# A change to a kernel

A Trainium2 kernel in raw Bass. Each change is traced through the code before it is run; then its result is given, and at the end why.

## The inputs

From the reference program:

~~~python
D_MODEL = 1024
BATCH = 1
SEQ = 2048
DEPTH = 1
CHUNK = 64
PLE_DIM = 256
CONV_DIM = 512
CONV_WIDTH = 31
N_HEADS = 8
N_KV_HEADS = 2
HEAD_DIM = 64
ATTN_DIM = N_HEADS * HEAD_DIM
KV_DIM = N_KV_HEADS * HEAD_DIM
GROUP = N_HEADS // N_KV_HEADS
WINDOW = 128
WINDOW_CHUNKS = WINDOW // CHUNK
ROPE_THETA = 10000.0
D_FF = 2816
FFN_CONV_WIDTH = 3
N_BRANCHES = 2
EPS = 1e-6
IN_DIM = 2 * CONV_DIM + ATTN_DIM + 2 * KV_DIM + N_BRANCHES * D_MODEL
kernel_name = "hybrid_conformer_swa_sink_gated_block"
_drawn_inputs = setup_inputs
def setup_inputs(seed: int = 0) -> dict:
    key = jax.random.key(seed)
    ks = jax.random.split(key, 24)
    L, D = DEPTH, D_MODEL
    gain = lambda k, n: 1.0 + _normal(k, (L, n), 0.05)
    return {
        "x": _normal(ks[0], (BATCH, SEQ, D), 1.0),
        "p": _normal(ks[1], (DEPTH, BATCH, SEQ, PLE_DIM), 1.0),
        "positions": (jnp.arange(SEQ, dtype=jnp.int32)[None, :]
                      + jax.random.randint(ks[2], (BATCH, 1), 0, 1024, dtype=jnp.int32)),
        "g_pre_mix": gain(ks[3], D),
        "w_in": _normal(ks[4], (L, D, IN_DIM), D ** -0.5),
        "conv_dw_w": _normal(ks[5], (L, CONV_WIDTH, CONV_DIM), CONV_WIDTH ** -0.5),
        "conv_dw_b": _normal(ks[6], (L, CONV_DIM), 0.02),
        "conv_ln_g": gain(ks[7], CONV_DIM),
        "conv_ln_b": _normal(ks[8], (L, CONV_DIM), 0.02),
        "w_conv_out": _normal(ks[9], (L, CONV_DIM, D), CONV_DIM ** -0.5),
        "attn_sinks": _normal(ks[10], (L, N_HEADS), 1.0),
        "w_attn_out": _normal(ks[11], (L, ATTN_DIM, D), ATTN_DIM ** -0.5),
        "w_out": _normal(ks[12], (L, D, D), D ** -0.5),
        "g_post_mix": gain(ks[13], D),
        "g_pre_ffn": gain(ks[14], D),
        "w_up": _normal(ks[15], (L, D, 2 * D_FF), D ** -0.5),
        "ffn_dw_w": _normal(ks[16], (L, FFN_CONV_WIDTH, D_FF), FFN_CONV_WIDTH ** -0.5),
        "ffn_dw_b": _normal(ks[17], (L, D_FF), 0.02),
        "w_down": _normal(ks[18], (L, D_FF, D), D_FF ** -0.5),
        "g_post_ffn": gain(ks[19], D),
        "w_ple": _normal(ks[20], (L, PLE_DIM, D), PLE_DIM ** -0.5),
        "w_ple_gate": _normal(ks[21], (L, D, D), D ** -0.5),
    }
def setup_inputs(seed=0):
    import zlib
    import numpy as np
    out = dict(_drawn_inputs(seed))
    spreads = {}
    factors = {'conv_ln_b': 3.695, 'attn_sinks': 8.0, 'ffn_dw_b': 5.066}
    for name, (base, spread) in spreads.items():
        noise = np.random.default_rng([zlib.crc32(name.encode()), seed]).standard_normal(out[name].shape)
        drawn = base * np.exp(spread * noise) if base else spread * noise
        out[name] = __import__('jax').numpy.asarray(drawn.astype(out[name].dtype))
    for name, factor in factors.items():
        out[name] = (out[name] * factor).astype(out[name].dtype)
    return out
~~~

## The kernel

This version passes the check below. Parts that the changes do not touch are left out, as marked.

~~~python
from contextlib import ExitStack
import numpy as np
import concourse.bass as bass
from concourse import mybir
F32 = mybir.dt.float32
F32R = mybir.dt.float32r
I32 = mybir.dt.int32
ALU = mybir.AluOpType
ACT = mybir.ActivationFunctionType
AX = mybir.AxisListType
ds = bass.ds
P = 128
# ... lines 13 to 25 left out
CH = 64
# ... lines 27 to 29 left out
FB = (0, 8, 16, NF)
# ... lines 31 to 33 left out
EPS = 1e-6
SCALE = HD ** -0.5
SLOTS = 3
B_GLU = 0
B_QKV = B_GLU + 2 * NC
B_GA = B_QKV + PAIRS + 2
B_MRG = B_GA + KD_
B_WO = B_MRG + 2 * KD_
B_UP = [0, 0, 0]
B_DN = [0, 0, 0]
_at = B_WO + KD_
for _q in range(3):
    _n = FB[_q + 1] - FB[_q]
    B_UP[_q], B_DN[_q] = _at, _at + 2 * _n
    _at += 2 * _n + _n * KD_ // 8
B_WP = _at
B_PG = B_WP + NP * KD_ // 8
NB = B_PG + KD_
assert NB == 122
GB_BLOCK = [B_MRG + i for i in (0, 1, 3, 5, 8, 9, 12, 13)]
AT_BLOCK = [B_MRG + i for i in (2, 6, 10, 14)]
CV_BLOCK = [B_MRG + i for i in (4, 7, 11, 15)]
FIRST_MERGE = [b for i in range(4) for b in (GB_BLOCK[2 * i], GB_BLOCK[2 * i + 1], AT_BLOCK[i])] + CV_BLOCK
def block_order():
    order = [(0, b) for b in range(B_GLU, B_GA)]
    for c in range(CHUNKS):
        order += [(c, b) for b in range(B_GA, B_MRG)]
        order += [(c, b) for b in (FIRST_MERGE if c == 0 else range(B_MRG, B_WO))]
        order += [(c, b) for b in range(B_WO, B_UP[0])]
        if c + 1 == CHUNKS:
            order.append((c, B_WP))
        if c + 1 < CHUNKS:
            order += [(c + 1, b) for b in range(B_GLU, B_QKV)]
        for q in range(3):
            ahead = 2 if q < 2 else 0
            order += [(c, b) for b in range(B_UP[q] + (2 if q else 0), B_DN[q])]
            order += [(c, B_DN[q] + FN + b) for b in range(ahead)]
            if c + 1 < CHUNKS and q == 2:
                order.append((c + 1, B_QKV))
            order += [(c, b) for b in range(B_DN[q], B_UP[q + 1] if q < 2 else B_WP)]
        if c + 1 < CHUNKS:
            order += [(c + 1, b) for b in range(B_QKV + 1, B_GA)]
        order += [(c, b) for b in range(B_WP + (c + 1 == CHUNKS), NB)]
    return order
ORDER = block_order()
PLACE = {cb: n for n, cb in enumerate(ORDER)}
FRESH = []
LOADED = []
STORED = []
_seen, _loads, _stores = set(), [0] * SLOTS, [0] * SLOTS
_count = 0
for _n, (_c, _b) in enumerate(ORDER):
    _fresh = _b not in _seen
# ... lines 87 to 94 stand in the diff
COLS = {}
def _col(name, n):
    COLS[name] = sum(w for _, w in COLS.values()), n
for _name, _n in (("g_pre_mix", KD_), ("conv_w", NC * TAPS), ("conv_b", NC), ("ln_g", NC), ("ln_b", NC),
                  ("g_post_mix", KD_), ("g_pre_ffn", KD_), ("ffn_w", NF * 3), ("ffn_b", NF), ("g_post_ffn", KD_),
                  ("sinks", 2 * PAIRS), ("inv_freq", 1), ("sin_sign", 1), ("eps", 1)):
    _col(_name, _n)
NCOL = sum(w for _, w in COLS.values())
X, LN, POST, PRE, PF = range(5)
def norm_order():
    order = [(X, 0), (LN, 0)]
    for c in range(CHUNKS):
        if c + 1 < CHUNKS:
            order.append((X, c + 1))
        order += [(POST, c), (PRE, c)]
        if c + 1 < CHUNKS:
            order.append((LN, c + 1))
        order.append((PF, c))
    return order
SUM_AT = {key: n for n, key in enumerate(norm_order())}
def summed_in_parts(key):
    return key[1] > (key[0] == X) if key[0] in (X, LN) else key[1] + 1 < CHUNKS
PART_AT = {key: n for n, key in enumerate(key for key in norm_order() if summed_in_parts(key))}
LAST_DIRECT = (X, 0), (POST, CHUNKS - 1), (PF, CHUNKS - 1)
SQ_AT = {}
_count = 0
for _key in SUM_AT:
    SQ_AT[_key] = _count
    _count += NC if _key[0] == LN else KD_
TWO_PI = 2 * np.pi
C1 = 6.28125
C2 = float(np.floor((TWO_PI - C1) * 2 ** 20) / 2 ** 20)
C3 = float(np.float32(TWO_PI - C1 - C2))
MAGIC = 1.5 * 2 ** 23
PI_IN = 3.1415925
def build_kernel(nc, x, p, positions, weights, columns, identity, split_weights, out):
    with ExitStack() as ctx:
        top = [(nc.sbuf_base + 63) // 64 * 64]
        def region(nbytes):
            at = top[0]
            top[0] += (nbytes + 63) // 64 * 64
            assert top[0] <= nc.sbuf_usable_end, top[0]
            return at
        def sb(name, shape, dt, at=None):
# ... lines 139 to 148 stand in the diff
        ca_hi = sb("ca_hi", [P, KD_, T], F32R, at)
        ca_lo = sb("ca_lo", [P, KD_, T], F32R, at + 16 * K)
        f_hi = sb("f_hi", [P, FN, T], F32R, at)
        f_lo = sb("f_lo", [P, FN, T], F32R, at + 16 * K)
        ple_first = sb("ple_first", [P, 6, T], F32, at + 16 * K)
        ple_rest = sb("ple_rest", [P, 2, T], F32, at + 8 * K)
        at = region(32 * K)
        y_hi = sb("y_hi", [P, KD_, T], F32R, at)
        y_lo = sb("y_lo", [P, KD_, T], F32R, at + 16 * K)
        h = sb("h", [P, KD_, T], F32)
        at = region(16 * K)
        gate_a = sb("gate_a", [P, KD_, T], F32, at)
        acc = sb("acc", [P, KD_, T], F32, at)
        at = region(4 * (NC * (HALO + T) + NC * T))
        conv_in = sb("conv_in", [P, NC, HALO + T], F32, at)
        conv_acc = sb("conv_acc", [P, NC, T], F32, at + 4 * NC * (HALO + T))
        x_in = sb("x_in", [P, KD_, T], F32, at)
        ple_last = sb("ple_last", [P, KD_, T], F32, at)
        conv_halo = sb("conv_halo", [P, NC, HALO], F32)
        ffn_halo = sb("ffn_halo", [P, NF, 2], F32)
        ffn_edge = sb("ffn_edge", [P, NF, 2], F32)
        ffn_et = sb("ffn_et", [P, NF], F32)
        kT = sb("kT", [P, CH + T], F32)
        v_odd = sb("v_odd", [P, TT, P], F32)
        v_even = sb("v_even", [P, TT + 1, P], F32)
        at = region(2 * K)
        v_feat = sb("v_feat", [P, T], F32, at)
        r_last = sb("r_last", [P, T], F32, at)
        at = region(8 * K)
        q_block = sb("q_block", [P, SUB, PAIRS, CH], F32, at)
        g_conv = sb("g_conv", [P, 2, T], F32, at)
        g_act = sb("g_act", [P, 2, T], F32, at + 4 * K)
        gate_b = sb("gate_b", [P, 2, T], F32, at)
        part_a = sb("part_a", [P, 2, T], F32, at + 4 * K)
        at = region(4 * K)
        sin_t = sb("sin_t", [P, T], F32, at)
        cos_t = sb("cos_t", [P, T], F32, at + 2 * K)
        trig = sb("trig", [P, 2, T], F32, at)
        at = region(4 * K)
        rope_a = sb("rope_a", [P, 2, T], F32, at)
        f_tmp = sb("f_tmp", [P, 2, T], F32, at)
        prob = sb("prob", [P, 2, PAIRS, P], F32, at)
        part_b = sb("part_b", [P, 2, T], F32, at)
        glu_sg = sb("glu_sg", [P, 2, T], F32, at)
        ple_sg = sb("ple_sg", [P, 2, T], F32, at)
        at = region(4 * K)
        rope_b = sb("rope_b", [P, 2, T], F32, at)
        probT = sb("probT", [P, 2, PAIRS, P], F32, at)
        y_tmp = sb("y_tmp", [P, 2, T], F32, at)
        ple_t = sb("ple_t", [P, 2, T], F32, at)
        at = region(6 * K)
        angle = sb("angle", [P, T], F32, at)
        turns = sb("turns", [P, T], F32, at + 2 * K)
        pos_i = sb("pos_i", [P, T], I32, at + 4 * K)
        at = region(4 * K)
# ... lines 204 to 208 left out
        at = region(2 * K)
# ... lines 210 to 220 left out
        at = region(32 * 7)
# ... lines 222 to 228 left out
        ps = ctx.enter_context(nc.psum_tensor("ps", [P, 8, T], F32))
# ... lines 230 to 243 left out
        def column(name, i=0):
            first, n = COLS[name]
            return col[:, first + i:first + i + 1]
        def column_range(name):
            first, n = COLS[name]
            return col[:, first:first + n]
# ... lines 250 to 253 left out
        def sum_bank(kind, c):
            return BC if kind != X else 6 if c == 1 else XS
# ... lines 256 to 267 left out
            return AT_BANK if c == 0 and i % 2 else CV_BANK
        def ple_bank(c, j):
            return ((1, 6) if c + 1 < CHUNKS else (6, 4))[j % 2]
        def ple_tile(c, j):
            return ple_last[:, j] if c + 1 == CHUNKS else ple_first[:, j] if j < 6 else ple_rest[:, j - 6]
        def dn_done(q, j):
            return B_DN[q] + ((FB[q + 1] - FB[q]) * (j + 1) - 1) // 8
        def up_done(t, half):
            return up_block(1) + 1 if t < 2 else up_block(t) + half
        ident_loaded = sem("ident_loaded")
        const_loaded, xh_loaded, pos_loaded, p_loaded, out_stored = map(
            sem, ("const_loaded", "xh_loaded", "pos_loaded", "p_loaded", "out_stored"))
        x_loaded = [sem(f"x_loaded_{t}") for t in range(TT)]
        w_loaded = [sem(f"w_loaded_{i}") for i in range(SLOTS)]
        w_stored = [sem(f"w_stored_{i}") for i in range(SLOTS)]
        setup = sem("setup")
        block_done = sem("block_done")
        w_hi_ready = sem("w_hi_ready")
        w_lo_ready = sem("w_lo_ready")
        u_scaled, u_hi_ready, u_lo_ready = map(sem, ("u_scaled", "u_hi_ready", "u_lo_ready"))
        row_root, row_square, row_step, bc_ready, s_hi_ready, s_lo_ready = map(
            sem, ("row_root", "row_square", "row_step", "bc_ready", "s_hi_ready", "s_lo_ready"))
        sq_ready, ss_added, ss_zeroed, ssum_done = map(sem, ("sq_ready", "ss_added", "ss_zeroed", "ssum_done"))
        trig_step, trig_ready, trig_done = map(sem, ("trig_step", "trig_ready", "trig_done"))
        glu_sig, glu_done, halo_in, halo_out, conv_tap = map(sem, ("glu_sig", "glu_done", "halo_in", "halo_out", "conv_tap"))
        rope_swapped, rope_step, rope_done, k_halo, v_out, vt_done, v_step, v_ready = map(
            sem, ("rope_swapped", "rope_step", "rope_done", "k_halo", "v_out", "vt_done", "v_step", "v_ready"))
        qk_done, sm_step, sm_ready, exp_done, pn_step, pn_ready, t_done, pt_ready, \
            pv_done, ao_hi, ao_lo, gate_a_ready = map(sem, (
                "qk_done", "sm_step", "sm_ready", "exp_done", "pn_step", "pn_ready",
                "t_done", "pt_ready", "pv_done", "ao_hi", "ao_lo", "gate_a_ready"))
        ln_summed, mean_ready, ln_centred, ln_scaled, silu_ready, c_hi, c_lo = map(
            sem, ("ln_summed", "mean_ready", "ln_centred", "ln_scaled", "silu_ready", "c_hi", "c_lo"))
        gate_b_ready, part_a_ready, merged, yt_ready, y_hi_ready, y_lo_ready, y2_out = map(
            sem, ("gate_b_ready", "part_a_ready", "merged", "yt_ready", "y_hi_ready", "y_lo_ready", "y2_out"))
        mid_step, h_mid, u2_ready, u2_hi, u2_lo = map(sem, ("mid_step", "h_mid", "u2_ready", "u2_hi", "u2_lo"))
        r_ready, gate_scaled, val_scaled = map(sem, ("r_ready", "gate_scaled", "val_scaled"))
        halo_kept, edge_step, edge_ready, tap0_ready, tap1_done, conv3_done, gelu_ready, ft_ready, f_hi_ready, f_lo_ready = map(
            sem, ("halo_kept", "edge_step", "edge_ready", "tap0_ready", "tap1_done", "conv3_done", "gelu_ready", "ft_ready",
                  "f_hi_ready", "f_lo_ready"))
        dn_first, dn_acc, dn_tile, p_hi, p_lo = map(
            sem, ("dn_first", "dn_acc", "dn_tile", "p_hi", "p_lo"))
        h3_step, h3_mid, h3_hi, h3_lo, ple_done, ple_out, ple_sig, ple_mul, out_ready = map(
            sem, ("h3_step", "h3_mid", "h3_hi", "h3_lo", "ple_done", "ple_out", "ple_sig", "ple_mul", "out_ready"))
        SETUPS = 7
        ones_rounded = sem("ones_rounded")
        block = ctx.enter_context(nc.Block())
        @block.sync
        def _(sp):
            sp.dma_start(col[:, :], columns).then_inc(const_loaded, 16)
            def load_x(c, k):
                sp.dma_start(x_in[:, 2 * k:2 * k + 2], x[c, :, 2 * k:2 * k + 2]).then_inc(x_loaded[k], 16)
            def load_h(c, k):
# ... lines 321 to 326 stand in the diff
                if n >= SLOTS:
                    sp.wait_ge(block_done, n - SLOTS + 1)
# ... lines 329 to 348 stand in the diff
            for n in range(len(ORDER)):
                c, b = ORDER[n]
                if n >= SLOTS and FRESH[n - (SLOTS - 1)]:
                    store_block(n - (SLOTS - 1))
                rows_with = (AT_BLOCK[3], CV_BLOCK[0], CV_BLOCK[1], CV_BLOCK[2]) if c == 0 else range(B_MRG + 9, B_MRG + 9 + TT)
                if c + 1 < CHUNKS and b in rows_with:
                    sp.wait_ge(silu_ready, (c + 1) * NC)
                    load_x(c + 1, rows_with.index(b))
                if 0 <= n - PLACE[0, B_WO + KD_ - 1] < TT:
                    sp.wait_ge(y_lo_ready, KD_)
                    load_h(0, n - PLACE[0, B_WO + KD_ - 1])
                if c and 0 <= b - (B_MRG + 2) < TT:
                    sp.wait_ge(out_stored, c * 16 * KD_)
                    load_h(c, b - (B_MRG + 2))
                if c + 1 == CHUNKS and b == B_WO:
                    sp.wait_ge(c_lo, CHUNKS * NC)
                    sp.dma_start(p_feat[:, :, :], p[c]).then_inc(p_loaded, 16)
                if b == B_UP[0] + SLOTS + 3:
                    sp.wait_ge(u2_lo, c * KD_ + KD_)
                    sp.dma_start(p_feat[:, :, :], p[c]).then_inc(p_loaded, 16)
                    if c + 1 < CHUNKS:
                        load_positions(c + 1)
                load_block(n)
                if n == SLOTS - 1:
                    sp.dma_start(ident[:, :], identity).then_inc(ident_loaded, 16)
                    store_block(0)
        @block.gpsimd
        def _(pool):
            for n in range(len(ORDER)):
# ... lines 378 to 388 stand in the diff
            copy = nc.scalar.activation
            act.wait_ge(const_loaded, 16)
            act.wait_ge(setup, SETUPS)
            def done(c, b):
                act.wait_ge(block_done, PLACE[c, b] + 1)
            def square(kind, c, j, src, slot):
                q = SQ_AT[kind, c] + j
                act.wait_ge(ss_added, q + 1)
                copy(sq[:, slot], src, ACT.Square).then_inc(sq_ready, 1)
            def sum_round(kind, c):
                act.wait_ge(ss_added, SQ_AT[kind, c] + (NC if kind == LN else KD_) + 2)
                copy(s_hi[:, :], ssum[:, :], ACT.Copy).then_inc(s_hi_ready, 1)
            def sum_root(kind, c, count):
                if summed_in_parts((kind, c)) and kind != LN:
                    sum_round(kind, c)
                act.wait_ge(ssum_done, SUM_AT[kind, c] + 1)
                copy(r_row[:, :], ps[:, sum_bank(kind, c)], ACT.Abs_reciprocal_sqrt, bias=column("eps"),
                     scale=1.0 / count).then_inc(row_root, 1)
                act.wait_ge(row_root, SUM_AT[kind, c] + 1)
                copy(sq[:, 0], r_row[:, :], ACT.Square).then_inc(row_square, 1)
            def x_squares(c, first, end):
                for j in range(first, end):
                    act.wait_ge(x_loaded[j // 2], (c + 1) * 16)
                    square(X, c, j, x_in[:, j], j % 2)
            def x_norm(c):
                x_squares(c, 0, KD_)
                sum_root(X, c, D)
            def u_tile(c, f):
                if c and f == 0:
                    done(c - 1, GB_BLOCK[KD_ - 1])
                act.wait_ge(u_scaled, c * KD_ + f + 1)
                copy(u_hi[:, f], u_tmp[:, f % 2], ACT.Copy).then_inc(u_hi_ready, 1)
            def glu_gate(c, j):
                done(c, B_GLU + 2 * j + 1)
                if j >= 2:
                    act.wait_ge(glu_done, c * NC + j - 1)
                copy(glu_sg[:, j % 2], ps[:, GLU_BANK[j][1]], ACT.Sigmoid).then_inc(glu_sig, 1)
            def sines(c):
                act.wait_ge(trig_ready, c * 2 + 1)
                copy(sin_t[:, :], trig[:, 0], ACT.Sin, scale=column("sin_sign")).then_inc(trig_done, 1)
                act.wait_ge(trig_ready, c * 2 + 2)
                copy(cos_t[:, :], trig[:, 1], ACT.Sin).then_inc(trig_done, 1)
            def rope_swap(c, j):
                done(c, B_QKV + j)
                if j >= 2:
                    act.wait_ge(rope_done, c * (PAIRS + 1) + j - 1)
                for q in range(4):
                    last = copy(rope_b[32 * q:32 * q + 32, j % 2], ps[32 * (q ^ 1):32 * (q ^ 1) + 32, qk_bank(c, j)],
                                ACT.Copy)
                last.then_inc(rope_swapped, 1)
            def value_out(c):
                done(c, B_QKV + PAIRS + 1)
                copy(v_feat[:, :], ps[:, V_BANK], ACT.Copy).then_inc(v_out, 1)
# ... lines 442 to 487 left out
            def centred_squares(c, first, end):
                for j in range(first, end):
                    act.wait_ge(ln_centred, c * NC + j + 1)
                    square(LN, c, j, conv_acc[:, j], j % 2)
            def silu(c, first, end):
                for j in range(first, end):
# ... lines 494 to 661 left out
                        warm_root()
                    act.wait_ge(dn_acc, c * 2 * KD_ + KD_ + j + 1)
                    square(PF, c, j, acc[:, j], j % 2)
                sum_root(PF, c, D)
                if more:
                    rope_swap(c + 1, 0)
                    rope_swap(c + 1, 1)
                    h3_tile(c, 0)
                    for j in range(1, PAIRS - 1):
                        h3_tile(c, 2 * j - 1)
                        h3_tile(c, 2 * j)
                        rope_swap(c + 1, j + 1)
                    rope_swap(c + 1, PAIRS)
                    h3_tile(c, 5)
                    ple_evict(c, 0)
                    ple_evict(c, 1)
                    h3_tile(c, 6)
                    ple_evict(c, 2)
                    ple_evict(c, 3)
                    value_out(c + 1)
                    for j in range(4, KD_):
                        ple_evict(c, j)
                    h3_tile(c, 7)
                    value_rows(c + 1)
                else:
                    for j in range(4, 7):
                        ple_evict(c, j)
                    for j in range(KD_):
                        h3_tile(c, j)
                        if j == 0:
                            ple_evict(c, 7)
                for j in range(4):
                    ple_gate(c, j)
                if more:
                    silu(c + 1, 0, NC)
                for j in range(4, KD_):
                    ple_gate(c, j)
                    if j == 4:
                        store(c, 0)
                    store(c, j - 3)
            for f in range(5, KD_):
                store(CHUNKS - 1, f)
            act.wait_ge(out_stored, CHUNKS * 16 * KD_)
        @block.tensor
        def _(pe):
            pe.wait_ge(const_loaded, 16)
            pe.wait_ge(setup, SETUPS)
            def ready(c, b):
                n = PLACE[c, b]
                if FRESH[n]:
                    pe.wait_ge(w_lo_ready, FRESH[n])
                else:
# ... lines 714 to 730 stand in the diff
                    for k in range(8):
                        if k == 4 and between is not None:
                            between()
                        by_rounded(ps[:, bank], c, b, k, hi[:, k], lo[:, k], k == 0)
                    ready(c, b)
                    for k in range(8):
                        last = by_remainder(ps[:, bank], c, b, k, hi[:, k], k == 7)
                    last.then_inc(block_done, 1)
                    return
                ready(c, b)
                for k in range(8):
                    if k == 4 and between is not None:
                        between()
                    last = product(ps[:, bank], c, b, k, hi[:, k], lo[:, k], k == 0, k == 7)
                last.then_inc(block_done, 1)
            def by_tile(c, b, banks, hi, lo, hi_there, lo_there, count, between=None):
                n = len(banks)
                if FRESH[PLACE[c, b]]:
                    for i in range(n):
                        if 2 * i == n and between is not None:
                            between()
                        ks = range(i * 8 // n, (i + 1) * 8 // n)
                        rounded_there(c, b + i)
                        for k in ks:
                            first = k * n % 8
# ... lines 756 to 765 stand in the diff
                                last = by_remainder(ps[:, banks[o]], c, b + i, k * n % 8 + o, hi[:, k], k == 7)
                        last.then_inc(block_done, 1)
                    return
                for k in range(8):
                    if k == 4 and between is not None:
                        between()
                    if k % (8 // n) == 0:
                        ready(c, b + k * n // 8)
# ... lines 774 to 784 stand in the diff
            def warm_up(n):
                for _ in range(n):
                    nc.tensor.matmul(ps[:, BC], ones[:, :], v_even[:, 0:TT].rearrange("p t n -> p (t n)"), start=True, stop=True)
            def token_sums(kind, c):
                bank = ps[:, sum_bank(kind, c)]
                if summed_in_parts((kind, c)):
                    pe.wait_ge(ones_rounded, 1)
                    pe.wait_ge(s_hi_ready, PART_AT[kind, c] + 1)
                    nc.tensor.matmul(bank, ones_r[:, :], s_hi[:, :], start=True, stop=False)
                    pe.wait_ge(s_lo_ready, PART_AT[kind, c] + 1)
                    nc.tensor.matmul(bank, ones_r[:, :], s_lo[:, :], start=False, stop=True).then_inc(ssum_done, 1)
                else:
                    pe.wait_ge(ss_added, SQ_AT[kind, c] + (NC if kind == LN else KD_) + 2)
                    nc.tensor.matmul(bank, ones[:, :], ssum[:, :], start=True, stop=True).then_inc(ssum_done, 1)
            def sums_but_last(kind, c):
                pe.wait_ge(y2_out, c * KD_ + 4)
                pe.wait_ge(ss_added, SQ_AT[kind, c] + KD_ - 1 + 2)
                nc.tensor.matmul(ps[:, BC], ones[:, :], ssum[:, :], start=True, stop=False)
            def sums_of_last(kind, c):
                pe.wait_ge(sq_ready, SQ_AT[kind, c] + KD_)
                nc.tensor.matmul(ps[:, BC], ones[:, :], sq[:, (KD_ - 1) % 2], start=False, stop=True).then_inc(ssum_done, 1)
            def glu_pair(c, j, between=None):
                if j == 2:
                    pe.wait_ge(glu_done, c * NC + 1)
                by_tile(c, B_GLU + 2 * j, GLU_BANK[j], u_hi, u_lo, u_hi_ready, u_lo_ready, c * KD_, between)
            def queries_keys(c):
                for j in range(PAIRS + 1):
                    if c == 0:
                        pe.wait_ge(glu_done, (2, 2, 3, 3, 4)[j])
                    full_block(c, B_QKV + j, qk_bank(c, j), u_hi, u_lo)
                full_block(c, B_QKV + PAIRS + 1, V_BANK, u_hi, u_lo)
            def value_rows(c):
                if c == 0:
                    pe.wait_ge(ident_loaded, 16)
                pe.wait_ge(v_out, c + 1)
                for t in range(TT):
                    last = nc.tensor.transpose(ps[:, V_BANK, P * t:P * t + P], v_feat[:, P * t:P * t + P], ident[:, :])
                last.then_inc(vt_done, 1)
            def scores(c, i):
                pe.wait_ge(rope_done, (c + 1) * (PAIRS + 1))
                if c and i == 0:
                    pe.wait_ge(ple_sig, c * KD_ - 4)
                for s in range(2):
                    for b in range(2):
                        for g in range(2):
                            rows = ds(CH * g, CH)
                            if s == 0:
                                keys = kT[rows, ds(2 * CH * i, 2 * CH)].rearrange("p (h k) -> p h k", h=2)[:, ::-1]
                            else:
                                keys = kT[rows, ds(2 * CH * i + CH, 2 * CH)]
                            last = nc.tensor.matmul(ps[:, SC + g, ds(2 * P * s + P * b, P)],
                                                    q_block[rows, 2 * i + s, 2 * b:2 * b + 2].rearrange("p a t -> p (a t)"), keys, start=True, stop=True)
                last.then_inc(qk_done, 1)
# ... lines 838 to 900 left out
            def conv_outs(c, i):
# ... lines 902 to 914 left out
                for k in range(NC):
                    pe.wait_ge(c_lo, c * NC + k + 1)
                    for n in range(2):
                        bank = ps[:, cv_bank(c, i)[n]]
                        if c:
                            last = product(bank, c, b, 2 * k + n, ca_hi[:, k], ca_lo[:, k], k == 0, k == NC - 1)
                        else:
                            by_rounded(bank, c, b, 2 * k + n, ca_hi[:, k], ca_lo[:, k], k == 0)
# ... lines 923 to 996 left out
            def ple_tiles(c, first, end, between=None):
                for j in range(first, end):
# ... lines 999 to 1002 left out
                    for k in range(NP):
                        last = product(ps[:, ple_bank(c, j)], c, B_WP + j // 4, (NP * j + k) % 8, f_hi[:, FN - NP + k],
                                       f_lo[:, FN - NP + k], k == 0, k == NP - 1)
                        if j == first and k == 0 and between is not None:
# ... lines 1007 to 1133 left out
        def _(dve):
# ... lines 1135 to 1146 left out
            def done(c, b):
                dve.wait_ge(block_done, PLACE[c, b] + 1)
            def sum_rest(kind, c):
                dve.wait_ge(s_hi_ready, PART_AT[kind, c] + 1)
                V.tensor_tensor(s_lo[:, :], ssum[:, :], s_hi[:, :].bitcast(F32), ALU.subtract).then_inc(s_lo_ready, 1)
            def token_norm(kind, c, count):
                at = SUM_AT[kind, c]
                if summed_in_parts((kind, c)) and kind != LN:
                    sum_rest(kind, c)
                dve.wait_ge(ssum_done, at + 1)
                if (kind, c) in LAST_DIRECT:
                    dve.sem_inc(ss_added, 1)
                dve.wait_ge(row_root, at + 1)
                V.tensor_scalar(ssum[:, :], ps[:, sum_bank(kind, c)], -0.5 / count, -0.5 * EPS, ALU.mult, ALU.add).then_inc(row_step, 1)
# ... lines 1161 to 1164 left out
                V.scalar_tensor_tensor(r_row[:, :] if kind == X else ps[:, BC], ssum[:, :], 1.5, r_row[:, :],
# ... lines 1166 to 1169 left out
            def add_square(kind, c, j):
                q = SQ_AT[kind, c] + j
                dve.wait_ge(ss_zeroed, SUM_AT[kind, c] + 1)
# ... lines 1173 to 1175 left out
            def x_adds(c, first, end):
                for j in range(first, end):
# ... lines 1178 to 1185 left out
            def u_rest(c, f):
                dve.wait_ge(u_hi_ready, c * KD_ + f + 1)
                V.tensor_tensor(u_lo[:, f], u_tmp[:, f % 2], u_hi[:, f].bitcast(F32), ALU.subtract).then_inc(u_lo_ready, 1)
# ... lines 1189 to 1223 left out
            def tap(j):
# ... lines 1225 to 1228 left out
                first, last, bank = next((f, l, b) for f, (l, b) in zip((0,) + tuple(r[0] + 1 for r in runs), runs) if t <= l)
                dst = ps[:, bank] if t < last else conv_acc[:, j]
                old = ps[:, bank] if t > first else conv_acc[:, j]
# ... lines 1232 to 1236 left out
                else:
                    dve.wait_ge(conv_tap, max(last_tap[j], last_tap[j - 2]) if j >= 2 and t == first else last_tap[j])
# ... lines 1239 to 1290 left out
            def score_maxima(c, i):
                scores = ps[:, SC:SC + 2].rearrange("p g (n k) -> p (g n) k", k=P)
                dve.wait_ge(qk_done, c * SUB // 2 + i + 1)
                if c == 0 and i == 0:
                    for g in range(2):
                        first = scores[:, 4 * g:4 * g + 2, CH:]
                        last = V.tensor_tensor(first, first, prev_bias[:, :].unsqueeze(1).broadcast_to([P, 2, CH]), ALU.add)
# ... lines 1298 to 1300 left out
                V.tensor_tensor(s_sink[:, :], column_range("sinks"), s_m[:, :], ALU.subtract)
                V.tensor_scalar(s_neg[:, :], s_m[:, :], -1.0, None, ALU.mult).then_inc(sm_ready, 1)
            def attend(c, i):
# ... lines 1304 to 1319 left out
                for s in range(2):
# ... lines 1321 to 1323 left out
                    V.tensor_tensor(ca_lo[:, NC:, now], ao, ca_hi[:, NC:, now].bitcast(F32), ALU.subtract).then_inc(ao_lo, 1)
# ... lines 1325 to 1345 left out
            def ln_rest(c, first, end):
                for j in range(first, end):
                    dve.wait_ge(c_hi, c * NC + j + 1)
                    V.tensor_tensor(ca_lo[:, j], silu_c[:, j % 2], ca_hi[:, j].bitcast(F32),
                                    ALU.subtract).then_inc(c_lo, 1)
            def merge(c, i):
                done(c, CV_BLOCK[i])
                done(c, AT_BLOCK[i])
                for n in range(2):
# ... lines 1355 to 1364 left out
                    V.tensor_tensor(y_lo[:, 2 * i + n], y_tmp[:, n], y_hi[:, 2 * i + n].bitcast(F32),
                                    ALU.subtract).then_inc(y_lo_ready, 1)
# ... lines 1367 to 1371 left out
            def merge_conv(i):
                done(0, CV_BLOCK[i])
                for n in range(2):
# ... lines 1375 to 1383 left out
                    V.tensor_tensor(y_lo[:, 2 * i + n], y_tmp[:, n], y_hi[:, 2 * i + n].bitcast(F32),
                                    ALU.subtract).then_inc(y_lo_ready, 1)
# ... lines 1386 to 1396 left out
            def u2_rest(c, j):
                dve.wait_ge(u2_hi, c * KD_ + j + 1)
                V.tensor_tensor(y_lo[:, j], u2_tmp[:, j % 2], y_hi[:, j].bitcast(F32), ALU.subtract).then_inc(u2_lo, 1)
# ... lines 1400 to 1413 left out
            def h_rest(c, j):
                dve.wait_ge(u2_hi, c * KD_ + j + 1)
                V.scalar_tensor_tensor(y_lo[:, j], h[:, j], column("g_pre_ffn", j), y_hi[:, j].bitcast(F32),
                                       ALU.mult, ALU.subtract).then_inc(u2_lo, 1)
# ... lines 1418 to 1441 left out
            def up_rest(c, t, among=0):
                dve.wait_ge(f_hi_ready, c * NF + t + 1)
                V.tensor_tensor(f_lo[:, t % 8], f_tmp[:, t % 2], f_hi[:, t % 8].bitcast(F32),
                                ALU.subtract).then_inc(f_lo_ready, 1)
                taps(among)
            def p_rest(count):
                for k in range(NP):
                    dve.wait_ge(p_hi, count + k + 1)
                    V.tensor_tensor(f_lo[:, FN - NP + k], p_feat[:, k],
                                    f_hi[:, FN - NP + k].bitcast(F32), ALU.subtract).then_inc(p_lo, 1)
# ... lines 1452 to 1467 left out
            def h3_rest(c, j):
                dve.wait_ge(h3_hi, c * KD_ + j + 1)
                V.tensor_tensor(y_lo[:, j], h[:, j], y_hi[:, j].bitcast(F32), ALU.subtract).then_inc(h3_lo, 1)
# ... lines 1471 to 1679 left out
def weight_stream(w_in, w_conv_out, w_attn_out, w_out, w_up, w_down, w_ple, w_ple_gate):
# ... lines 1681 to 1694 left out
    first = 2 * NC
    heads = across_groups(w_in[:, first * P:(first + PAIRS) * P], 1)
    for j in range(PAIRS):
        column_of(heads, j)
    for j in range(PAIRS, PAIRS + 2):
        column_of(w_in, first + j)
    first += PAIRS + 2
    for j in range(KD_):
        column_of(w_in, first + j)
    merged = [None] * (2 * KD_)
    for j in range(KD_):
        merged[GB_BLOCK[j] - B_MRG] = _tiles(w_in, range(8), [first + KD_ + j] * 8)
# ... lines 1707 to 1713 left out
        column_of(w_out, j)
    for q in range(3):
        ts = range(FB[q], FB[q + 1])
        if q == 0:
            by_tile(w_up, (0, NF, 1, NF + 1))
            ts = range(2, FB[1])
        pairs(w_up, ts, NF)
        for j in range(KD_):
            column_of(w_down, j, list(range(FB[q], FB[q + 1])))
    for j in range(KD_):
        column_of(w_ple, j)
    by_tile(w_ple_gate, range(4))
    for j in range(4, KD_):
        column_of(w_ple_gate, j)
    stream = np.stack(tiles).reshape(NB, 8, P, P)
    return np.ascontiguousarray(stream.transpose(0, 2, 1, 3)).reshape(NB, P, 8 * P)
def column_array(g_pre_mix, conv_dw_w, conv_dw_b, conv_ln_g, conv_ln_b, g_post_mix, g_pre_ffn, ffn_dw_w, ffn_dw_b,
                 g_post_ffn, attn_sinks):
    def cols(v):
        return v.reshape(-1, P).T
    def taps(w):
        return w.T.reshape(-1, P, w.shape[0]).transpose(1, 0, 2).reshape(P, -1)
    half = HD // 2
    inv_freq = (10000.0 ** (-np.arange(half) / half)).astype(np.float32)
    sign = np.where(np.arange(P) % HD < half, -1.0, 1.0).astype(np.float32)
    parts = {
        "g_pre_mix": cols(g_pre_mix), "conv_w": taps(conv_dw_w), "conv_b": cols(conv_dw_b), "ln_g": cols(conv_ln_g),
        "ln_b": cols(conv_ln_b), "g_post_mix": cols(g_post_mix), "g_pre_ffn": cols(g_pre_ffn), "ffn_w": taps(ffn_dw_w),
        "ffn_b": cols(ffn_dw_b), "g_post_ffn": cols(g_post_ffn),
        "sinks": np.repeat(np.repeat(attn_sinks.reshape(2, 1, 2, 2), 2, axis=1).reshape(8, 2).T, CH, axis=0),
        "inv_freq": np.tile(inv_freq, P // half)[:, None], "sin_sign": sign[:, None],
        "eps": np.full((P, 1), EPS, np.float32),
    }
    return np.ascontiguousarray(np.concatenate([parts[n] for n in COLS], axis=1))
def by_chunk(rows):
    return np.ascontiguousarray(rows.reshape(CHUNKS, T, -1, P).transpose(0, 3, 2, 1))
def kernel(x, p, positions, g_pre_mix, w_in, conv_dw_w, conv_dw_b, conv_ln_g, conv_ln_b, w_conv_out, attn_sinks,
           w_attn_out, w_out, g_post_mix, g_pre_ffn, w_up, ffn_dw_w, ffn_dw_b, w_down, g_post_ffn, w_ple, w_ple_gate):
    import concourse.bacc as bacc
    from concourse.bass_utils import run_bass_kernel_spmd
    n = {k: np.asarray(v) for k, v in locals().items() if k not in ("bacc", "run_bass_kernel_spmd")}
    arrays = {
        "x": by_chunk(n["x"][0]),
        "p": by_chunk(n["p"][0, 0]),
        "positions": np.ascontiguousarray(n["positions"]),
        "weights": weight_stream(*(n[k][0] for k in ("w_in", "w_conv_out", "w_attn_out", "w_out", "w_up", "w_down",
                                                     "w_ple", "w_ple_gate"))),
        "columns": column_array(*(n[k][0] for k in ("g_pre_mix", "conv_dw_w", "conv_dw_b", "conv_ln_g", "conv_ln_b",
                                                    "g_post_mix", "g_pre_ffn", "ffn_dw_w", "ffn_dw_b", "g_post_ffn",
                                                    "attn_sinks"))),
        "identity": np.eye(P, dtype=np.float32),
    }
# ... lines 1766 to 1772 stand in the diff
    return got.results[0]["out_h"].reshape(CHUNKS, P, KD_, T).transpose(0, 3, 2, 1).reshape(1, SEQ, D)
~~~

## The check

Each version is built for the chip and then run in the instruction-level simulator with its race detector on. The run must end, and the outputs must be finite and agree with the reference within bounds. A version can fail by a data race, a semaphore race, a deadlock, NaN or inf, wrong values, a read of memory that it has not written, or a refusal by the build. The simulator fills memory that was never written with NaN and refuses most reads of bytes that still belong to an earlier tile. The race detector takes semaphore waits and drains, with what follows from them, as order. Queue order serves between TensorE's matmuls and transposes, except in the row-tile case below; on another engine it does not order a compute instruction's write after an earlier compute instruction's read, whatever the distance. It also counts as data races, when nothing orders them, two engines on one PSUM bank and 32-partition quadrant, reads included; two matmuls from different row tiles of one tiling mode into one bank and quadrant; and two Pool instructions in which different Q7 cores both read or both write the same 16 partitions, the cores being counted from each operand's start partition. A wait on an engine's compute instruction covers its earlier compute instructions. Most reads of SBUF or PSUM bytes last written under another tensor's name are refused, padding included.

## Change 1, to the kernel above

~~~diff
--- before.py
+++ after.py
@@ -87,8 +87,8 @@
     _seen.add(_b)
     _count += _fresh
     FRESH.append(_count if _fresh else 0)
-    _loads[_n % SLOTS] += 16 if _fresh else 32
-    _stores[_n % SLOTS] += 32 if _fresh else 0
+    _loads[_n % SLOTS] += 16
+    _stores[_n % SLOTS] += 16 if _fresh else 0
     LOADED.append(_loads[_n % SLOTS])
     STORED.append(_stores[_n % SLOTS])
 assert len(ORDER) == NB * CHUNKS and _count == NB
@@ -139,10 +139,10 @@
             n = 4 * int(np.prod(shape[1:]))
             return nc.alloc_sbuf_tensor_at(name, shape, dt, offset=region(n) if at is None else at)
         K = 1024
-        w_hi = sb("w_hi", [P, SLOTS, 8, P], F32R)
-        at = region(SLOTS * 4 * K)
-        w_lo = sb("w_lo", [P, SLOTS, 8, P], F32R, at)
-        w_stage = sb("w_stage", [P, SLOTS, 8, P], F32, at)
+        at = region(SLOTS * 8 * K)
+        w_hi = sb("w_hi", [P, 2 * SLOTS, 8, P], F32R, at)
+        w_lo = sb("w_lo", [P, 2 * SLOTS - 1, 8, P], F32R, at + 4 * K)
+        w_stage = sb("w_stage", [P, 2 * SLOTS - 1, 8, P], F32, at + 4 * K)
         u_hi = sb("u_hi", [P, KD_, T], F32R)
         u_lo = sb("u_lo", [P, KD_, T], F32R)
         at = region(32 * K)
@@ -321,6 +321,8 @@
                 sp.dma_start(h[:, 2 * k:2 * k + 2], x[c, :, 2 * k:2 * k + 2]).then_inc(xh_loaded, 16)
             def load_positions(c):
                 sp.dma_start(pos_i[:, :], positions[0:1, ds(c * T, T)].broadcast_to([P, T])).then_inc(pos_loaded, 16)
+            def w_pair(slot):
+                return w_hi[:, 2 * slot:2 * slot + 2].bitcast(F32).rearrange("p i k n -> p (i k n)")
             def load_block(n):
                 b = ORDER[n][1]
                 slot = n % SLOTS
@@ -329,20 +331,14 @@
                     if FRESH[n - SLOTS]:
                         sp.wait_ge(w_stored[slot], STORED[n - SLOTS])
                 if FRESH[n]:
-                    sp.dma_start(w_stage[:, slot].rearrange("p k n -> p (k n)"), weights[b]).then_inc(w_loaded[slot], 16)
-                else:
-                    sp.dma_start(w_hi[:, slot].bitcast(F32).rearrange("p k n -> p (k n)"),
-                                 split_weights[b, 0]).then_inc(w_loaded[slot], 16)
-                    sp.dma_start(w_lo[:, slot].bitcast(F32).rearrange("p k n -> p (k n)"),
-                                 split_weights[b, 1]).then_inc(w_loaded[slot], 16)
+                    sp.dma_start(w_stage[:, 2 * slot].rearrange("p k n -> p (k n)"), weights[b]).then_inc(w_loaded[slot], 16)
+                else:
+                    sp.dma_start(w_pair(slot), split_weights[b]).then_inc(w_loaded[slot], 16)
             def store_block(n):
                 b = ORDER[n][1]
                 slot = n % SLOTS
                 sp.wait_ge(w_lo_ready, FRESH[n])
-                sp.dma_start(split_weights[b, 0],
-                             w_hi[:, slot].bitcast(F32).rearrange("p k n -> p (k n)")).then_inc(w_stored[slot], 16)
-                sp.dma_start(split_weights[b, 1],
-                             w_lo[:, slot].bitcast(F32).rearrange("p k n -> p (k n)")).then_inc(w_stored[slot], 16)
+                sp.dma_start(split_weights[b], w_pair(slot)).then_inc(w_stored[slot], 16)
             load_positions(0)
             for t in range(TT):
                 load_x(0, t)
@@ -378,11 +374,11 @@
                 if FRESH[n]:
                     slot = n % SLOTS
                     pool.wait_ge(w_loaded[slot], LOADED[n])
-                    nc.gpsimd.tensor_copy(w_hi[:, slot], w_stage[:, slot]).then_inc(w_hi_ready, 1)
+                    nc.gpsimd.tensor_copy(w_hi[:, 2 * slot], w_stage[:, 2 * slot]).then_inc(w_hi_ready, 1)
                     pool.wait_ge(w_hi_ready, FRESH[n])
                     for k in range(0, 8, 2):
-                        last = nc.gpsimd.tensor_tensor(w_lo[:, slot, k:k + 2], w_stage[:, slot, k:k + 2],
-                                                       w_hi[:, slot, k:k + 2].bitcast(F32), ALU.subtract)
+                        last = nc.gpsimd.tensor_tensor(w_lo[:, 2 * slot, k:k + 2], w_stage[:, 2 * slot, k:k + 2],
+                                                       w_hi[:, 2 * slot, k:k + 2].bitcast(F32), ALU.subtract)
                     last.then_inc(w_lo_ready, 1)
         @block.scalar
         def _(act):
@@ -714,17 +710,17 @@
                     pe.wait_ge(w_loaded[n % SLOTS], LOADED[n])
             def product(bank, c, b, kk, hi, lo, start, stop):
                 slot = PLACE[c, b] % SLOTS
-                nc.tensor.matmul(bank, w_hi[:, slot, kk], hi, start=start, stop=False)
-                nc.tensor.matmul(bank, w_hi[:, slot, kk], lo, start=False, stop=False)
-                return nc.tensor.matmul(bank, w_lo[:, slot, kk], hi, start=False, stop=stop)
+                nc.tensor.matmul(bank, w_hi[:, 2 * slot, kk], hi, start=start, stop=False)
+                nc.tensor.matmul(bank, w_hi[:, 2 * slot, kk], lo, start=False, stop=False)
+                return nc.tensor.matmul(bank, w_lo[:, 2 * slot, kk], hi, start=False, stop=stop)
             def rounded_there(c, b):
                 pe.wait_ge(w_hi_ready, FRESH[PLACE[c, b]])
             def by_rounded(bank, c, b, kk, hi, lo, start):
                 slot = PLACE[c, b] % SLOTS
-                nc.tensor.matmul(bank, w_hi[:, slot, kk], hi, start=start, stop=False)
-                nc.tensor.matmul(bank, w_hi[:, slot, kk], lo, start=False, stop=False)
+                nc.tensor.matmul(bank, w_hi[:, 2 * slot, kk], hi, start=start, stop=False)
+                nc.tensor.matmul(bank, w_hi[:, 2 * slot, kk], lo, start=False, stop=False)
             def by_remainder(bank, c, b, kk, hi, stop):
-                return nc.tensor.matmul(bank, w_lo[:, PLACE[c, b] % SLOTS, kk], hi, start=False, stop=stop)
+                return nc.tensor.matmul(bank, w_lo[:, PLACE[c, b] % SLOTS * 2, kk], hi, start=False, stop=stop)
             def full_block(c, b, bank, hi, lo, between=None):
                 if FRESH[PLACE[c, b]]:
                     rounded_there(c, b)
@@ -756,10 +752,10 @@
                             slot = PLACE[c, b + i] % SLOTS
                             pe.wait_ge(hi_there, count + k + 1)
                             for o in range(n):
-                                nc.tensor.matmul(ps[:, banks[o]], w_hi[:, slot, first + o], hi[:, k], start=(k == 0), stop=False)
+                                nc.tensor.matmul(ps[:, banks[o]], w_hi[:, 2 * slot, first + o], hi[:, k], start=(k == 0), stop=False)
                             pe.wait_ge(lo_there, count + k + 1)
                             for o in range(n):
-                                nc.tensor.matmul(ps[:, banks[o]], w_hi[:, slot, first + o], lo[:, k], start=False, stop=False)
+                                nc.tensor.matmul(ps[:, banks[o]], w_hi[:, 2 * slot, first + o], lo[:, k], start=False, stop=False)
                         ready(c, b + i)
                         for k in ks:
                             for o in range(n):
@@ -774,11 +770,11 @@
                     slot, first = PLACE[c, b + k * n // 8] % SLOTS, k * n % 8
                     pe.wait_ge(hi_there, count + k + 1)
                     for o in range(n):
-                        nc.tensor.matmul(ps[:, banks[o]], w_hi[:, slot, first + o], hi[:, k], start=(k == 0), stop=False)
-                        nc.tensor.matmul(ps[:, banks[o]], w_lo[:, slot, first + o], hi[:, k], start=False, stop=False)
+                        nc.tensor.matmul(ps[:, banks[o]], w_hi[:, 2 * slot, first + o], hi[:, k], start=(k == 0), stop=False)
+                        nc.tensor.matmul(ps[:, banks[o]], w_lo[:, 2 * slot, first + o], hi[:, k], start=False, stop=False)
                     pe.wait_ge(lo_there, count + k + 1)
                     for o in range(n):
-                        last = nc.tensor.matmul(ps[:, banks[o]], w_hi[:, slot, first + o], lo[:, k], start=False,
+                        last = nc.tensor.matmul(ps[:, banks[o]], w_hi[:, 2 * slot, first + o], lo[:, k], start=False,
                                                 stop=(k == 7))
                     if (k + 1) * n % 8 == 0:
                         last.then_inc(block_done, 1)
@@ -1766,7 +1762,7 @@
     nc = bacc.Bacc("TRN2", target_bir_lowering=False, num_devices=1, dynamic_dma_scratch_size=1024)
     args = {k: nc.dram_tensor(f"in_{k}", a.shape, mybir.dt.from_np(a.dtype), kind="ExternalInput").ap()
             for k, a in arrays.items()}
-    split_weights = nc.dram_tensor("split_weights", (NB, 2, P, 8 * P), F32, kind="Internal").ap()
+    split_weights = nc.dram_tensor("split_weights", (NB, P, 2 * 8 * P), F32, kind="Internal").ap()
     out = nc.dram_tensor("out_h", (CHUNKS, P, KD_, T), F32, kind="ExternalOutput").ap()
     build_kernel(nc, split_weights=split_weights, out=out, **args)
     got = run_bass_kernel_spmd(nc, [{f"in_{k}": a for k, a in arrays.items()}], core_ids=[0])
~~~

### Trace

1. The hunks in order:
   - Prelude: `_loads` adds 16 for every block (was 32 when not fresh). `_stores` adds 16 for a fresh block (was 32). This touches `LOADED` and `STORED`, hence waits on `w_loaded[slot]` and `w_stored[slot]`.
   - Allocation: one `region(SLOTS * 8 * K)`. `w_hi` has 6 sub-blocks at `at`; `w_lo` and `w_stage` have 5 sub-blocks at `at + 4 * K`.
   - Sync: new helper `w_pair(slot)`, a view of `w_hi[:, 2 * slot:2 * slot + 2]`.
   - `load_block` and `store_block`: the stage index becomes `2 * slot`, and each pair of DMAs becomes one.
   - Pool: copy and subtract index `2 * slot`.
   - TensorE: `product`, `by_rounded`, `by_remainder` and both halves of `by_tile` index `2 * slot`.
   - DRAM: `split_weights` becomes `(NB, P, 2 * 8 * P)`.

2. Addresses. One sub-block is 8 * 128 * 4 = 4096 bytes per partition. `w_hi[:, i]` sits at `at + 4096*i`. `w_lo[:, i]` and `w_stage[:, i]` sit at `at + 4096*(i+1)`.
   - Slot 0: hi at +0, lo and stage at +4096.
   - Slot 1: hi at +8192, lo at +12288.
   - Slot 2: hi at +16384, lo at +20480.
   - Highest index into `w_lo` is 4, below 5, ending at +24576, which is the region's 24 KiB. Before, 12 KiB plus 12 KiB was taken, so the space does not grow. Hi and lo of different slots never share bytes through the indices used.

3. Shapes. `w_pair(slot)` is [128, 2, 8, 128] bitcast to F32 and merged to [128, 2048], contiguous 8 KiB. `split_weights[b]` is [128, 2048]. The counts agree, dim 0 is the partitions, and nothing steps partitions in a later dim. The first 1024 columns hold hi and the next 1024 lo, in the same order on store and load.

4. Semaphore counts. For n = 0, 1, 2, all fresh, `LOADED` is 16 on each slot and one DMA adds 16. For n = 3 it is 32 on slot 0. A later non-fresh block adds 16 and issues one DMA of 16. `STORED[0]` is 16 with one store of 16. Can two loads in flight share `w_loaded[slot]`? `load_block(n)` waits for `block_done >= n - 2`, which TensorE reaches only after block n-3 was consumed, and that followed its own full load count. The counts close.

5. Is the slot overwritten while its store reads it? `store_block(n)` is issued in iteration n+2; `load_block(n+3)` waits on `w_stored[slot] >= STORED[n]` when `FRESH[n]`. For n = 0: store in iteration 2, load 3 waits for 16. The store itself waits on `w_lo_ready >= FRESH[n]`, which covers the earlier copy on Pool. The reload of a stored block reads DRAM after this same wait has been passed on sync, since every reload comes more than three places later. The order closes.

6. Pool, slot 0. The copy reads `w_stage[:, 0]` (+4096), last written by the load under the name `w_stage`, and writes `w_hi[:, 0]` (+0). The subtract reads `w_stage[:, 0, k:k+2]` and `w_hi[:, 0, k:k+2]` and writes `w_lo[:, 0, k:k+2]` on the stage's own bytes, two k at a time. Each piece consumes only its own stage bytes. The `w_hi_ready` wait orders the copy before the subtract. After k = 0, 2, 4, 6 all of +4096 to +8191 was last written under the name `w_lo`. This matches the old aliasing of stage and lo, and the names agree for these reads.

7. TensorE in the fresh pass. `by_rounded` reads `w_hi[:, 2 * slot]`, written by Pool as `w_hi`. `by_remainder` reads `w_lo[:, PLACE[c, b] % SLOTS * 2]`; the precedence gives `(PLACE % 3) * 2`, the lo half, written by Pool as `w_lo`. Both close on fresh blocks.

8. Under which name were the bytes of the store written? `store_block(0)` is called at `n == SLOTS - 1`, that is n = 2, with `sp.dma_start(split_weights[b], w_pair(slot))`. The source is `w_hi[:, 0:2]`, bytes +0 to +8191. Bytes +0 to +4095 were last written as `w_hi` by the Pool copy. Bytes +4096 to +8191 were last written as `w_lo` by the subtract (step 6). `w_hi[:, 1]` is not written under the name `w_hi` by any line: Pool writes only `w_hi[:, 2 * slot]`, and no `w_pair` load has run yet, since blocks 0, 1, 2 are fresh. The check refuses most reads of bytes last written under another tensor's name. Is the `bitcast(F32)` an escape? It changes the dtype of the view, while the tensor remains `w_hi`. The read therefore falls under the refusal, and `sp.wait_ge(w_lo_ready, FRESH[n])` gives order without changing the owner. The old code read `w_lo[:, slot]` by its own name in a separate DMA.

9. The reload. For a non-fresh block, `sp.dma_start(w_pair(slot), split_weights[b])` writes both halves as `w_hi`. Then `product` reads `w_lo[:, 2 * slot, kk]`, whose bytes +4096 on were last written as `w_hi`. That is the same kind of refusal, first met with the first non-fresh block in chunk 1's GLU part, placed well after block 0.

10. Operand legality. The matmuls take F32R views of unchanged 128 by 128 shape, and the DMA sides are both F32, so no cast arises. The Trainium skill ("DMA: Bandwidth & Descriptors") says a DMA's full increment of 16 shows that all its data landed, which is what the new single counts rely on. A merged row of 8 KiB with 128 partitions is far from the descriptor limit.

11. Weighing. Addresses, shapes, counts and ordering hold, so on silicon the bytes would be the right ones. What does not hold is ownership: each merged transfer crosses from the `w_hi` name into bytes that the rest of the kernel writes and reads as `w_lo`. The store of block 0 meets this on every schedule, early in the run; the reload would meet it later. The forecast is a refused read of bytes that belong to another tensor, at the first `store_block`.

Verdict before the run: it reads memory that it has not written, or goes out of bounds (chance of passing: 4 in 100).

### Result

The version read memory that it had not written, or went out of bounds.

~~~text
RuntimeError: Attempt to read data for sbuf tensor w_hi_49 (id: 6) accessed memory that's potentially conflicting with
  - w_lo_50 (line 140, 
~~~

## Trying a fix

Steps 8 and 9 already found it: `w_hi_49`, id 6, is the tensor read through `w_pair`, and `w_lo_50` owns the half that Pool wrote as `w_lo`. Line 140 allocates in `sb`; the message is cut there. Both halves need one owner, so `w_lo` becomes a view of `w_hi`.

~~~diff
--- before.py
+++ after.py
@@ -142,5 +142,5 @@
         at = region(SLOTS * 8 * K)
         w_hi = sb("w_hi", [P, 2 * SLOTS, 8, P], F32R, at)
-        w_lo = sb("w_lo", [P, 2 * SLOTS - 1, 8, P], F32R, at + 4 * K)
+        w_lo = w_hi[:, 1:]
         w_stage = sb("w_stage", [P, 2 * SLOTS - 1, 8, P], F32, at + 4 * K)
         u_hi = sb("u_hi", [P, KD_, T], F32R)
~~~

`w_hi[:, 1:]` starts 4 KiB into the region, so index `2 * slot` of `w_lo` keeps its address while Pool, TensorE and both merged transfers share one name. `w_stage` is still read only before its own piece is overwritten. Counts, waits and the 24 KiB total stay as they are. The remaining risks are integer indexing on a sliced view and a later fault that the early refusal hid; both look small. Chance of passing: 90 in 100.

The patched version passed the check.

The run confirms that one owner for both halves satisfies the check, and that the integer indexing on the sliced view builds; the patched version was not run on a chip. The patch only quiets the check: addresses, waits and instructions are the same as before. It gives up nothing of the change, since each stored or reloaded block still moves in one DMA. The same line also covers the reload, which no run tested alone.

## Why change 1 failed

The check's rule decides the case: most reads of bytes last written under another tensor's name are refused, the read through `w_pair` among them. Before the change, two DMAs each moved their half under the name that wrote it. The message names no instruction; the store of block 0 is the likely one.

Only the checker objects: by the code's arithmetic the stored bytes are the right ones, ordered by `w_lo_ready`. No chip run shows it.

The trace in hindsight. Step 8 decided it, by asking under which name each half of the store's source was last written; steps 2 and 6 gave it the addresses and the writers. Step 9 is wrong in one detail: it names `product` as the reader, but chunk 1's GLU blocks, where it places the first meeting, go through `glu_pair` to the second half of `by_tile`, which reads `w_lo[:, slot, first + o]` with the new index `2 * slot`. The verdict does not rest on that detail. The result settles the doubt in step 8 whether `bitcast(F32)` escapes the check: the message still names the tensor `w_hi`. The reload fault of step 9 never showed in a run, because the store comes first. The patched version does not have it, since there `w_lo` is a view of `w_hi`, so the load and the matmuls use one tensor.

To carry over. When two DMAs over separately named tensors are merged into one that spans both, check for each byte of the merged source which tensor name wrote it last, and for each later reader which name the merged load wrote; correct addresses and waits do not satisfy this check.
